# A change to a kernel

A Trainium2 kernel in raw Bass. Each change is traced through the code before it is run; then its result is given, and at the end why.

## The inputs

From the reference program:

~~~python
D_MODEL = 1024
BATCH = 1
SEQ = 1024
DEPTH = 1
HEAD_DIM = 64
HEADS_PER_GROUP = 4
DILATION_GROUPS = ((128, 1), (512, 4), (2048, 16))
N_GROUPS = len(DILATION_GROUPS)
ATTN_WIDTH = N_GROUPS * HEADS_PER_GROUP * HEAD_DIM
ATTN_OUT = HEADS_PER_GROUP * HEAD_DIM
ROPE_THETA = 500000.0
ROPE_DIM = HEAD_DIM // 4
NEG_BIG = -1e30
HYENA_WIDTH = D_MODEL // 2
HYENA_ORDER = 2
HYENA_EMB = 33
HYENA_BANDS = (HYENA_EMB - 1) // 2
HYENA_FILTER_HIDDEN = 64
HYENA_SHORT = 3
HYENA_DECAY_SHORT_PCT = 0.3
HYENA_DECAY_LONG_PCT = 1.5
HYENA_DECAY_TARGET = 1e-2
HYENA_FILTER_INIT = 0.05
PEER_HEADS = 8
PEER_NKEYS = 128
PEER_EXPERTS = PEER_NKEYS * PEER_NKEYS
PEER_KEY_DIM = 128
PEER_TOPK = 16
PEER_CHUNK = 128
N_BRANCH = 2
IN_WIDTH = (HYENA_ORDER + 1) * HYENA_WIDTH + 3 * ATTN_WIDTH + N_BRANCH * D_MODEL
DN_ALPHA = (2.0 * DEPTH) ** 0.25
DN_BETA = (8.0 * DEPTH) ** -0.25
ADA_INIT = 0.2
LN_EPS = 1e-5
kernel_name = 'hybrid_hyena_dilated_attn_peer_encoder'
def setup_inputs(seed: int = 0) -> dict:
    key = jax.random.key(seed)
    ks = jax.random.split(key, 32)
    f32 = jnp.float32
    def nrm(k, shape, scale):
        return jax.random.normal(k, shape, f32) * scale
    L, D, HW, HFH = DEPTH, D_MODEL, HYENA_WIDTH, HYENA_FILTER_HIDDEN
    return {
        'x': nrm(ks[0], (BATCH, SEQ, D), 1.0),
        'c': nrm(ks[1], (BATCH, D), 1.0),
        'positions': jnp.broadcast_to(jnp.arange(SEQ, dtype=jnp.int32)[None, :], (BATCH, SEQ)),
        'w_ada': nrm(ks[2], (L, D, 6 * D), ADA_INIT * D ** -0.5),
        'b_ada': nrm(ks[3], (L, 6 * D), 0.02),
        'w_in': nrm(ks[4], (L, D, IN_WIDTH), D ** -0.5),
        'hy_conv_w': nrm(ks[5], (L, HYENA_SHORT, 3 * HW), HYENA_SHORT ** -0.5),
        'hy_conv_b': nrm(ks[6], (L, 3 * HW), 0.02),
        'hy_f1_w': nrm(ks[7], (L, HYENA_EMB, HFH), HYENA_EMB ** -0.5),
        'hy_f1_b': nrm(ks[8], (L, HFH), 0.1),
        'hy_f1_freq': 1.0 + nrm(ks[9], (L, HFH), 0.01),
        'hy_f2_w': nrm(ks[10], (L, HFH, HFH), HFH ** -0.5),
        'hy_f2_b': nrm(ks[11], (L, HFH), 0.1),
        'hy_f2_freq': 1.0 + nrm(ks[12], (L, HFH), 0.01),
        'hy_f3_w': nrm(ks[13], (L, HFH, 2 * HYENA_ORDER * HW), HYENA_FILTER_INIT * HFH ** -0.5),
        'hy_bias': nrm(ks[14], (L, HYENA_ORDER, HW), 1.0),
        'w_branch_hyena': nrm(ks[15], (L, HW, D), HW ** -0.5),
        'w_branch_attn': nrm(ks[16], (L, ATTN_OUT, D), ATTN_OUT ** -0.5),
        'w_out': nrm(ks[17], (L, D, D), DN_BETA * D ** -0.5),
        'ln1_g': 1.0 + nrm(ks[18], (L, D), 0.01),
        'ln1_b': nrm(ks[19], (L, D), 0.01),
        'peer_wq': nrm(ks[20], (L, D, PEER_HEADS * 2 * PEER_KEY_DIM), D ** -0.5),
        'peer_keys': nrm(ks[21], (L, PEER_HEADS, 2, PEER_NKEYS, PEER_KEY_DIM), PEER_KEY_DIM ** -0.5),
        'peer_u': nrm(ks[22], (L, PEER_EXPERTS, D), D ** -0.5),
        'peer_v': nrm(ks[23], (L, PEER_EXPERTS, D), DN_BETA),
        'ln2_g': 1.0 + nrm(ks[24], (L, D), 0.01),
        'ln2_b': nrm(ks[25], (L, D), 0.01),
    }
def setup_inputs(seed=0):
    import zlib
    import numpy as np
    out = dict(_drawn_inputs(seed))
    spreads = {}
    factors = {'hy_f1_freq': 7.466, 'hy_f2_freq': 7.204, 'ln2_g': 5.715, 'ln2_b': 5.61}
    for name, (base, spread) in spreads.items():
        noise = np.random.default_rng([zlib.crc32(name.encode()), seed]).standard_normal(out[name].shape)
        drawn = base * np.exp(spread * noise) if base else spread * noise
        out[name] = jnp.asarray(drawn.astype(out[name].dtype))
    for name, factor in factors.items():
        out[name] = (out[name] * factor).astype(out[name].dtype)
    return out
~~~

## The kernel

This version passes the check below. Parts that the changes do not touch are left out, as marked.

~~~python
import math
from contextlib import ExitStack
import numpy as np
import concourse.bass as bass
from concourse import mybir
F32 = mybir.dt.float32
F32R = mybir.dt.float32r
F16 = mybir.dt.float16
I32 = mybir.dt.int32
U32 = mybir.dt.uint32
ALU = mybir.AluOpType
ACT = mybir.ActivationFunctionType
# ... lines 13 to 15 left out
D = 1024
KT = D // P
HALF = 512
HW = 512
HEADS = 12
HD = 64
# ... lines 22 to 24 left out
NK = 128
TOPK = 16
ALPHA = 2.0 ** 0.25
EPS = 1e-5
# ... lines 29 to 37 left out
        self.eng, self.sem, self.base, self.n = eng, sem, 0, 0
    def link(self, ins, K=None):
        self.n += 1
        ins.then_inc(self.sem, 1)
        if K is None:
            self.eng.wait_ge(self.sem, self.base + self.n)
        else:
            hold(self.eng, K, self.sem, self.base + self.n)
# ... lines 46 to 63 left out
    def sem(name):
        used.append(nc.alloc_semaphore(name=prefix + name))
        return used[-1]
# ... lines 67 to 77 left out
        chain.link(v.scalar_tensor_tensor(out=x, in0=turns, scalar=-part, in1=x, op0=ALU.mult, op1=ALU.add))
# ... lines 79 to 83 left out
        sem = cleared_sems(nc, ctx, "su_")
# ... lines 85 to 158 left out
def stage_spectra(nc, S, K, T):
    ctx = ExitStack()
    with ctx:
        sb = lambda n, s, d=F32: ctx.enter_context(nc.sbuf_tensor("sp_" + n, s, d))
        sem = cleared_sems(nc, ctx, "sp_")
# ... lines 164 to 195 left out
        def _(pool):
# ... lines 197 to 203 left out
            for o in range(2):
# ... lines 205 to 207 left out
                for lt in range(0, KT, 2):
                    n = o * KT + lt
                    pool.wait_ge(hi_ok, n + 1)
                    nc.gpsimd.tensor_tensor(taps_l[:, :, lt, :], pm[:, lt % 2, :, :], taps_h[:, :, lt, :].bitcast(F32),
                                            ALU.subtract).then_inc(lo_pool, 1)
# ... lines 213 to 215 left out
        def _(pe):
            def finish(third):
                pe.wait_ge(ada_ok, KT * (third + 1))
                for e in range(2):
                    k = 2 * third + e
                    row = k % 3 == 2
# ... lines 222 to 268 left out
        def _(act):
            for o in range(2):
                for lt in range(KT):
# ... lines 272 to 275 left out
                    nc.scalar.activation(taps_h[:, :, lt, :], pm[:, lt % 2, :, :], ACT.Copy).then_inc(hi_ok, 1)
                for q in range(FT):
                    n = o * FT + q
                    for j in range(2):
# ... lines 280 to 282 left out
                        nc.scalar.activation(odd[:, j, :], ps[:, 4 + 2 * j + 1, :], ACT.Copy).then_inc(odd_ok, 1)
# ... lines 284 to 289 left out
        def _(dve):
            v = nc.vector
            ch = Chain(dve, chain_s)
            def ada_step(e):
# ... lines 294 to 298 left out
                else:
                    dve.wait_ge(ada_ok, e)
                    v.scalar_tensor_tensor(out=part, in0=wada[:, e % 2, :], scalar=K["silu"][:, k:k + 1], in1=part,
                                           op0=ALU.mult, op1=ALU.add).then_inc(ada_ok, 1)
            def take(third):
                for e in range(2):
                    k = 2 * third + e
                    dve.wait_ge(ada_mm, k + 1)
                    if k % 3 == 2:
                        row = K["ada_row"][:, k // 3 * 2:k // 3 * 2 + 2, :]
                        v.scalar_tensor_tensor(out=row, in0=ps[:, 2 * e:2 * e + 2, :], scalar=1.0, in1=row,
                                               op0=ALU.add, op1=ALU.add).then_inc(ada_out, 1)
                    else:
                        a = k - (k > 2)
                        col = K["ada_col"][:, a * KT:(a + 1) * KT]
                        v.tensor_tensor(col, ps[:, 2 * e, 0:KT], col, ALU.add).then_inc(ada_out, 1)
            ch.link(v.memset(ones[:, :], 1.0))
            dve.wait_ge(decay_in, 32)
            for o in range(2):
                for lt in range(KT):
# ... lines 319 to 328 left out
                    if lt == 0:
                        ch.n += 1
                        dve.wait_ge(chain_s, ch.n)
                        row = pm[0:1, 0, :, :]
                        ch.link(v.tensor_tensor(row[:, 0, :], row[:, 0, :], row[:, 1, :], ALU.add))
                        ch.link(v.tensor_scalar(row[:, 0, :], row[:, 0, :], 0.5, None, ALU.mult))
                        v.tensor_copy(row[:, 1, :], row[:, 0, :]).then_inc(pm_ok, 1)
                    if lt % 2 == 1:
                        dve.wait_ge(hi_ok, n + 1)
                        v.tensor_tensor(taps_l[:, :, lt, :], pm[:, 1, :, :], taps_h[:, :, lt, :].bitcast(F32),
                                        ALU.subtract).then_inc(lo_dve, 1)
                        ada_step(3 * FT * o + lt // 2)
                for q in range(FT):
# ... lines 342 to 344 left out
                    for j in range(2):
# ... lines 346 to 350 left out
                        if j == 0:
                            v.tensor_tensor(far, even, other, ALU.subtract).then_inc(spec_ok, 1)
                        else:
                            v.tensor_tensor(far, other, even, ALU.subtract).then_inc(spec_ok, 1)
# ... lines 355 to 359 left out
def stage_qkv(nc, S, K, T):
    ctx = ExitStack()
    with ctx:
        sb = lambda n, s, d=F32: ctx.enter_context(nc.sbuf_tensor("pj_" + n, s, d))
        sem = cleared_sems(nc, ctx, "pj_")
# ... lines 365 to 400 left out
        def _(pool):
            for n in range(QN):
# ... lines 403 to 405 left out
                for j in range(PIECES):
# ... lines 407 to 409 left out
                    nc.gpsimd.tensor_tensor(w_l[:, s, ks(j), :], w[:, ks(j), :], w_h[:, s, ks(j), :].bitcast(F32),
                                            ALU.subtract).then_inc(w_ok, 1)
# ... lines 412 to 449 left out
        def _(act):
            for k in range(KT):
                act.wait_ge(u_ok, k + 1)
                nc.scalar.activation(u_h[:, k, :], xk[:, k % XS, :], ACT.Copy).then_inc(u_hi, 1)
            for i in range(QN * KT):
# ... lines 455 to 459 left out
                if i < RN:
                    act.wait_ge(dve_q, i + 1)
                    plain = lambda t: t.rearrange("p (h e) -> p h e", e=HD)[:, :, ROT:HD]
                    nc.scalar.activation(plain(rows[:, s, :]), plain(qps[:, tt % 4, 0:QC]), ACT.Copy).then_inc(act_q, 1)
                else:
                    if i >= RN + 4:
                        act.wait_ge(stored[s], 16 * ((i - RN) // 4))
                    nc.scalar.activation(rows[:, s, :], qps[:, tt % 4, 0:QC], ACT.Copy).then_inc(act_q, 1)
# ... lines 468 to 472 left out
        def _(dve):
# ... lines 474 to 477 left out
            def low(k):
                dve.wait_ge(u_hi, k + 1)
                v.tensor_tensor(u_l[:, k, :], xk[:, k % XS, :], u_h[:, k, :].bitcast(F32), ALU.subtract).then_inc(u_lo, 1)
# ... lines 481 to 491 left out
            for k in range(KT):
                dve.wait_ge(x_in[k % XS], 16 * (k // XS + 1))
                v.tensor_scalar(xk[:, k % XS, :], xk[:, k % XS, :], K["ada_col"][:, KT + k:KT + k + 1],
                                K["ada_col"][:, k:k + 1], ALU.mult, ALU.add).then_inc(u_ok, 1)
# ... lines 496 to 498 left out
            for i in range(RN):
# ... lines 500 to 512 left out
                v.tensor_tensor(dst[:, :, ROPE:ROT], by[0][:, :, ROPE:ROT], by[1][:, :, 0:ROPE], ALU.add).then_inc(rot, 1)
# ... lines 514 to 520 left out
def stage_mix(nc, S, K, T):
    ctx = ExitStack()
    with ctx:
        sb = lambda n, s, d=F32: ctx.enter_context(nc.sbuf_tensor("at_" + n, s, d))
        sem = cleared_sems(nc, ctx, "at_")
# ... lines 526 to 605 left out
        def _(pool):
            for c in range(CM_TILES):
# ... lines 608 to 612 left out
                nc.gpsimd.tensor_tensor(w_l[:, c % 2, :, :], w[:, :, :], w_h[:, c % 2, :, :].bitcast(F32),
                                        ALU.subtract).then_inc(w_ok, 1)
# ... lines 615 to 688 left out
        def _(act):
            def expo(n):
                act.wait_ge(s_ok, n + 1)
                nc.scalar.activation(prob[:, :], prob[:, :], ACT.Exp, bias=top[:, 1:2],
                                     scale=HD ** -0.5, accum_out=den[:, n:n + 1]).then_inc(p_ok, 1)
            def put_c(m):
# ... lines 695 to 702 left out
                if c < HY_TILES:
                    if c >= 3 and h == 0:
                        act.wait_ge(conv_stored[c % 3], 16 * (c // 3))
                    nc.scalar.activation(conv[:, c % 3, cut], cps[:, h, :], ACT.Identity, bias=cb[:, c:c + 1],
                                         scale=cw[:, c, 1:2]).then_inc(mid_ok, 1)
                nc.scalar.activation(out_c[:, s, cut], cps[:, h, :], ACT.Copy).then_inc(c_out, 1)
# ... lines 709 to 711 left out
            def put_y(g):
                r, b = divmod(g, 2)
                act.wait_ge(yt_mm, g + 1)
                nc.scalar.activation(ya[:, :, :].rearrange("p c (b m r) -> p r b c m", b=2, r=4)[:, r, b, :, :],
                                     ytps[:, 0:256].rearrange("p (c m) -> p c m", c=2), ACT.Copy).then_inc(yt_ok, 1)
# ... lines 717 to 720 left out
            for n in range(UNITS):
# ... lines 722 to 724 left out
                nc.scalar.activation(prob_t[:, CUT:], tps[:, CUT:KEYS], ACT.Copy).then_inc(t_act, 1)
# ... lines 726 to 740 left out
        def _(dve):
            v = nc.vector
            def mask_scores(n):
# ... lines 744 to 749 left out
                v.tensor_tensor(prob[:, :], sps[:, 0:KEYS], mask[:, b, :], ALU.add).then_inc(s_used, 1)
# ... lines 751 to 757 left out
            def normalise(n):
                r, b, hs = part(n)
                dve.wait_ge(pv_mm, n + 1)
                v.reciprocal(rden[:, n:n + 1], den[:, n:n + 1]).then_inc(rden_ok, 1)
# ... lines 762 to 765 left out
            def conv_sides(c):
# ... lines 767 to 770 left out
                v.scalar_tensor_tensor(out=out[:, 1:SEQ], in0=out_c[:, s, 0:SEQ - 1], scalar=cw[:, c, 0:1], in1=out[:, 1:SEQ],
                                       op0=ALU.mult, op1=ALU.add).then_inc(side_ok, 1)
                dve.wait_ge(side_ok, c + 1)
                v.scalar_tensor_tensor(out=out[:, 0:SEQ - 1], in0=out_c[:, s, 1:SEQ], scalar=cw[:, c, 2:3], in1=out[:, 0:SEQ - 1],
                                       op0=ALU.mult, op1=ALU.add).then_inc(conv_ok, 1)
# ... lines 776 to 790 left out
def stage_hyena(nc, S, K, T):
    ctx = ExitStack()
    with ctx:
        sb = lambda n, s, d=F32: ctx.enter_context(nc.sbuf_tensor("hy_" + n, s, d))
        sem = cleared_sems(nc, ctx, "hy_")
# ... lines 796 to 844 left out
        def _(pool):
# ... lines 846 to 849 left out
            def y_low(n):
                pool.wait_ge(y_hi, n + 1)
                nc.gpsimd.tensor_tensor(y_l[:, n % FT, :, :], pm[:, :, :], y_h[:, n % FT, :, :].bitcast(F32),
                                        ALU.subtract).then_inc(y_lo, 1)
# ... lines 854 to 932 left out
        def _(act):
            def z_high(o, tt):
                act.wait_ge(tp, o * KT + tt + 1)
                nc.scalar.activation(z_h[:, tt, :], turned(tt), ACT.Copy).then_inc(z_hi, 1)
            for o in range(2):
# ... lines 938 to 942 left out
                for j in range(FT):
# ... lines 944 to 947 left out
                    nc.scalar.activation(odd[:, :, :], ps[:, 4 * s + 2:4 * s + 4, :], ACT.Copy).then_inc(odd_ok, 1)
                    act.wait_ge(y_ok, n + 1)
                    nc.scalar.activation(y_h[:, j, :, :], pm[:, :, :], ACT.Copy).then_inc(y_hi, 1)
# ... lines 951 to 954 left out
        def _(dve):
            v = nc.vector
            ch = Chain(dve, chain_s)
            def z_low(o, tt):
                dve.wait_ge(z_hi, o * KT + tt + 1)
                v.tensor_tensor(z_l[:, tt, :], turned(tt), z_h[:, tt, :].bitcast(F32), ALU.subtract).then_inc(z_lo, 1)
# ... lines 961 to 1009 left out
def stage_merge(nc, S, K, T):
    ctx = ExitStack()
    with ctx:
        sb = lambda n, s, d=F32: ctx.enter_context(nc.sbuf_tensor("me_" + n, s, d))
        sem = cleared_sems(nc, ctx, "me_")
# ... lines 1015 to 1046 left out
        def _(pool):
            pool.sem_inc(w_ok, 2)
            with pool.Fori(0, KT // 2) as i:
                for s in range(2):
                    pool.wait_ge(w_hi, 2 * i + s + 1)
                    nc.gpsimd.tensor_tensor(w_l[:, s, :, :], w[:, s, :, :], w_h[:, s, :, :].bitcast(F32),
                                            ALU.subtract).then_inc(w_ok, 1)
# ... lines 1054 to 1070 left out
        def _(act):
            for c in range(NY):
                if c == NH:
                    act.wait_ge(ya_in, 16)
                nc.scalar.activation(y_h[:, c, :], src[c], ACT.Copy).then_inc(y_hi, 1)
            with act.Fori(0, KT // 2) as i:
                for s in range(2):
# ... lines 1078 to 1080 left out
                    nc.scalar.activation(w_h[:, s, :, :], w[:, s, :, :], ACT.Copy).then_inc(w_hi, 1)
# ... lines 1082 to 1084 left out
                    nc.scalar.activation(K["wo_h"][:, bass.ds(n, 1), :][:, 0, :], wo[:, s, :], ACT.Copy).then_inc(wo_hi, 1)
        @block.vector
        def _(dve):
# ... lines 1088 to 1091 left out
            for c in range(NY):
                dve.wait_ge(y_hi, c + 1)
                v.tensor_tensor(y_l[:, c, :], src[c], y_h[:, c, :].bitcast(F32), ALU.subtract).then_inc(y_lo, 1)
            with dve.Fori(0, KT // 2) as i:
                ch.loop(i, 2 * 3)
                for s in range(2):
# ... lines 1098 to 1106 left out
                    v.tensor_tensor(K["wo_l"][:, bass.ds(n, 1), :][:, 0, :], wo[:, s, :],
                                    K["wo_h"][:, bass.ds(n, 1), :][:, 0, :].bitcast(F32), ALU.subtract).then_inc(wo_lo, 1)
            ch.done(KT // 2)
def layer_norm(nc, ch, K, sq, norm, row, stats, gain, base):
    v = nc.vector
    for h in range(2):
        v.bn_stats(stats[:, 6 * h:6 * h + 6], row[:, h * HALF:(h + 1) * HALF]).then_inc(ch.sem, 1)
        ch.n += 1
    hold(ch.eng, K, ch.sem, ch.base + ch.n)
    v.bn_aggr(stats[:, 12:14], stats[:, 0:12]).then_inc(ch.sem, 1)
    ch.n += 1
    ch.eng.wait_ge(ch.sem, ch.base + ch.n)
    v.tensor_scalar(stats[:, 13:14], stats[:, 13:14], EPS, None, ALU.add).then_inc(sq, 1)
    ch.eng.wait_ge(*norm)
    ch.link(v.reciprocal(stats[:, 15:16], stats[:, 14:15]))
    ch.link(v.scalar_tensor_tensor(out=row, in0=row, scalar=stats[:, 12:13], in1=gain, op0=ALU.subtract, op1=ALU.mult))
    return v.scalar_tensor_tensor(out=row, in0=row, scalar=stats[:, 15:16], in1=base, op0=ALU.mult, op1=ALU.add)
def stage_out(nc, S, K, T):
    ctx = ExitStack()
    with ctx:
        sb = lambda n, s, d=F32: ctx.enter_context(nc.sbuf_tensor("ou_" + n, s, d))
        sem = cleared_sems(nc, ctx, "ou_")
        w_h, w_l = K["wo_h"], K["wo_l"]
        m_h, m_l = sb("m_h", [P, KT, KT, P], F32R), sb("m_l", [P, KT, KT, P], F32R)
        ln = sb("ln", [P, 2, D])
        x, row = sb("x", [P, 2, D]), sb("row", [P, 2, D])
        stats = sb("stats", [P, 16])
# ... lines 1134 to 1138 left out
        x_used, var_ok, root_ok, row_ok, turned, u_ok = (sem(n) for n in ("x_used", "var_ok", "root_ok", "row_ok", "turned", "u_ok"))
# ... lines 1140 to 1143 left out
        def _(sp):
            for n in range(KT):
# ... lines 1146 to 1148 left out
                if n == 1:
                    sp.dma_start(ln[:, :, :], T["ln"][0:2, :].partition_broadcast(P)).then_inc(ln_in, 16)
        @block.gpsimd
        def _(pool):
            for n in range(KT):
                pool.wait_ge(m_hi, n + 1)
                nc.gpsimd.tensor_tensor(m_l[:, n, :, :], K["merged"][:, :, tokens(n)], m_h[:, n, :, :].bitcast(F32),
                                        ALU.subtract).then_inc(m_lo, 1)
        @block.tensor
        def _(pe):
# ... lines 1159 to 1168 left out
            def turn(n):
                s = n % 2
                pe.wait_ge(row_ok, n + 1)
# ... lines 1172 to 1186 left out
        def _(act):
# ... lines 1188 to 1190 left out
            for n in range(KT):
                nc.scalar.activation(m_h[:, n, :, :], K["merged"][:, :, tokens(n)], ACT.Copy).then_inc(m_hi, 1)
            for n in range(KT):
                s = n % 2
                act.wait_ge(var_ok, n + 1)
                nc.scalar.activation(stats[:, 14:15], stats[:, 13:14], ACT.Sqrt).then_inc(root_ok, 1)
                act.wait_ge(row_ok, n + 1)
                act.dma_start(rows(S["x1"], n), row[:, s, :]).then_inc(stored[s], 16)
                act.wait_ge(turned, n + 3)
                for k in range(KT):
                    last = nc.scalar.activation(K["u2"][:, k, tokens(n)],
                                                tps[:, 2 * s + k // 4, (k % 4) * P:(k % 4 + 1) * P], ACT.Identity,
                                                bias=K["ada_col"][:, 2 * KT + k:2 * KT + k + 1],
                                                scale=K["ada_col"][:, 3 * KT + k:3 * KT + k + 1])
# ... lines 1205 to 1208 left out
        def _(dve):
# ... lines 1210 to 1213 left out
            for n in range(KT):
# ... lines 1215 to 1224 left out
                layer_norm(nc, ch, K, var_ok, (root_ok, n + 1), r, stats, ln[:, 0, :], ln[:, 1, :]).then_inc(row_ok, 1)
def stage_query(nc, S, K, T):
    ctx = ExitStack()
    with ctx:
        sb = lambda n, s, d=F32: ctx.enter_context(nc.sbuf_tensor("qu_" + n, s, d))
        sem = lambda n: ctx.enter_context(nc.semaphore("qu_" + n))
# ... lines 1231 to 1252 left out
        def _(pool):
            pool.sem_inc(w_ok, 2)
            with pool.Fori(0, HP // 2) as i:
                for s in range(2):
                    pool.wait_ge(w_hi, 2 * i + s + 1)
                    nc.gpsimd.tensor_tensor(w_l[:, s, :, :], w[:, s, :, :], w_h[:, s, :, :].bitcast(F32),
                                            ALU.subtract).then_inc(w_ok, 1)
# ... lines 1260 to 1301 left out
        def _(act):
# ... lines 1303 to 1306 left out
            for k in range(KT):
                nc.scalar.activation(u_h[:, k, :], K["u2"][:, k, :], ACT.Copy).then_inc(u_hi, 1)
            def high(s, n, i):
                act.wait_ge(w_in[s], 16 * (i + 1))
                act.wait_ge(mm, 2 * n + 2)
                nc.scalar.activation(w_h[:, s, :, :], w[:, s, :, :], ACT.Copy).then_inc(w_hi, 1)
            def take(s, n):
                act.wait_ge(mm, 2 * n + 5)
                act.wait_ge(s_mm, n + 1)
                nc.scalar.activation(q[:, s, 0:HALF], qps[:, 2 * s, :], ACT.Copy).then_inc(q_act, 1)
            def put(s, n, i):
                hold(act, K, s_mm, n + 3)
                act.wait_ge(stored[s], 16 * (i + 1))
                nc.scalar.activation(sc[:, s, 0:4, :], sps[:, 2 * s, :].rearrange("p (a k) -> p a k", k=NK),
                                     ACT.Copy).then_inc(s_act, 1)
# ... lines 1322 to 1347 left out
        def _(dve):
# ... lines 1349 to 1351 left out
            for k in range(KT):
                dve.wait_ge(u_hi, k + 1)
                v.tensor_tensor(u_l[:, k, :], K["u2"][:, k, :], u_h[:, k, :].bitcast(F32), ALU.subtract).then_inc(u_lo, 1)
# ... lines 1355 to 1379 left out
GATHERED = 2
# ... lines 1381 to 1385 left out
CANDS = sum((hi - lo) * n for lo, hi, n in BLOCKS_C)
# ... lines 1387 to 1393 left out
def stage_select(nc, S, K, T):
    ctx = ExitStack()
    with ctx:
        sb = lambda n, s, d=F32: ctx.enter_context(nc.sbuf_tensor("se_" + n, s, d))
        sem = lambda n: ctx.enter_context(nc.semaphore("se_" + n))
# ... lines 1399 to 1457 left out
        def _(pool):
            def low(n):
                pool.wait_ge(ut_hi, n + 1)
                nc.gpsimd.tensor_tensor(ut_l[:, n % 2, :, :], ut[:, n % 2, :, :], ut_h[:, n % 2, :, :].bitcast(F32),
                                        ALU.subtract).then_inc(ut_ok, 1)
# ... lines 1463 to 1501 left out
        def _(act):
            def split(a):
                act.wait_ge(ut_in[a % 2], 16 * (a // 2 + 1))
                if a >= 2:
                    act.wait_ge(a_mm, 2 * a - 2)
                nc.scalar.activation(ut_h[:, a % 2, :, :], ut[:, a % 2, :, :], ACT.Copy).then_inc(ut_hi, 1)
            def tokens(n):
                for c in range(AT):
                    a = AT * n + c
                    slot = a % 2
                    split(a + 1)
# ... lines 1513 to 1527 left out
            def put_picks(n):
                act.wait_ge(t_mm, n + 1 - GATHERED)
                nc.scalar.activation(K["sel"][:, :, (n - GATHERED) * P:(n - GATHERED + 1) * P],
                                     tps[:, :].rearrange("p (a t) -> p a t", t=P), ACT.Copy).then_inc(t_ok, 1)
            split(0)
# ... lines 1533 to 1539 left out
        def _(dve):
# ... lines 1541 to 1568 left out
            def tokens(n):
# ... lines 1570 to 1587 left out
                v.tensor_tensor(kd[:, :, :, :], kt[:, :, 1:, :], kt[:, :, :TOPK, :], ALU.subtract)
                halves = kv[:, :, :].rearrange("p (h two) k -> p h two k", two=2)
                at = 0
                for lo, hi, width in BLOCKS_C:
                    wide = [P, PH, hi - lo, width]
                    last = v.tensor_tensor(cand[:, :, at:at + (hi - lo) * width].rearrange("p h (a b) -> p h a b", b=width),
                                           halves[:, :, 0, lo:hi].unsqueeze(3).to_broadcast(wide),
                                           halves[:, :, 1, 0:width].unsqueeze(2).to_broadcast(wide), ALU.add)
# ... lines 1596 to 1600 left out
                v.tensor_tensor(e[:, :, :], cv[:, :, :], first, ALU.subtract).then_inc(e_in, 1)
# ... lines 1602 to 1612 left out
                ch.link(v.tensor_tensor(within[:, 0, :], within[:, 0, :], within[:, 1, :], ALU.add))
                ch.link(v.tensor_tensor(by_rank(places[:, 1, :]), by_head(within[:, 0, :]), by_head(within[:, 2, :]), ALU.add))
# ... lines 1615 to 1623 left out
                while width > 1:
                    ch.link(v.tensor_tensor(hit[:, :, 0:width, :], hit[:, :, 0:width, :], hit[:, :, width:2 * width, :], ALU.add))
# ... lines 1626 to 1628 left out
                ch.link(v.tensor_tensor(sel[:, s, 0:2, :], hit[:, :, 0, :], hit[:, :, 1, :], ALU.add))
                dots(len(todo))
                if not dense:
                    ch.link(v.tensor_scalar(whole[:, :], sel[:, s, 0, :], float(NK), None, ALU.mult))
                    ch.link(v.tensor_tensor(K["pick"][:, n, :], whole[:, :], sel[:, s, 1, :], ALU.add))
                    v.sem_inc(pick_ok, 1)
            def shares(n):
                dve.wait_ge(e_ok, n + 1)
                ch.link(v.tensor_reduce(tot[:, 0, :], e[:, :, :], AX, ALU.add))
                ch.link(v.reciprocal(tot[:, 1, :], tot[:, 0, :]))
# ... lines 1639 to 1646 left out
GATE_SCALE = 2.0 ** 15
def stage_gates(nc, S, K, T):
    ctx = ExitStack()
    with ctx:
        sb = lambda n, s, d=F32: ctx.enter_context(nc.sbuf_tensor("ga_" + n, s, d))
        sem = lambda n: ctx.enter_context(nc.semaphore("ga_" + n))
# ... lines 1653 to 1668 left out
        chain_s, f_ok, mm, act_out = (sem(n) for n in ("chain", "f_ok", "mm", "act_out"))
# ... lines 1670 to 1691 left out
        def _(sp):
# ... lines 1693 to 1695 left out
            with sp.Fori(0, BESIDE // 2 - 1) as i:
# ... lines 1697 to 1709 left out
        def _(pe):
            pe.sem_inc(mm, 4)
            pe.sem_inc(a_mm, 4)
            for i in range(TURNS):
                for q in range(TILES):
# ... lines 1715 to 1717 left out
                    for h in range(2):
# ... lines 1719 to 1724 left out
                        for b in (todo[:-1], todo[-1:])[h]:
                            m, e = GROUPS * i + b, b % 4
                            pe.wait_ge(f_ok, m + 1)
# ... lines 1728 to 1734 left out
        def _(act):
# ... lines 1736 to 1739 left out
            def split(s, n, i):
                act.wait_ge(ut_in[s], 16 * (i + 1))
                act.wait_ge(a_mm, 2 * n + 2)
                nc.scalar.activation(ut_h[:, s, :, :], ut[:, s, :, :], ACT.Copy).then_inc(ut_hi, 1)
            def scatter_out(m):
                hold(act, K, mm, m + 5)
                block, b = m // BLOCK, m % BLOCK
                nc.scalar.activation(wide[block % 2][:, :, b * G:(b + 1) * G],
                                     ps[:, m % 4, :].rearrange("p (t i) -> p i t", i=NK), ACT.Copy,
                                     scale=1.0 / GATE_SCALE).then_inc(act_out, 1)
# ... lines 1750 to 1755 left out
            def weigh(m):
                act.wait_ge(hot_ok, m + 1)
                b = m % 4
                for part in (1, 0):
                    for t in BY_ACT:
                        at = m * G + t
                        last = nc.scalar.activation(first[:, b, part, t, :], first[:, b, 0, t, :], ACT.Copy,
                                                    scale=gs[:, part, at:at + 1])
                last.then_inc(f_ok, 1)
# ... lines 1765 to 1769 left out
            for n in range(BESIDE):
                i, q, a = n // TILES, n % TILES, n % 2
                split(1 - a, n + 1, n // 2)
# ... lines 1773 to 1800 left out
        def _(dve):
# ... lines 1802 to 1809 left out
            ch.link(v.tensor_tensor(gs[:, 1, :], gs[:, 1, :], gs[:, 0, :], ALU.subtract))
            v.sem_inc(shares_ok, 1)
            def one_hot(m, b):
                dve.wait_ge(mm, m + 1)
                for t in range(G):
                    at = slice(m * G + t, m * G + t + 1)
                    v.tensor_scalar(second[:, b, t, :], iota[:, :], K["sel"][:, 1, at], None, ALU.is_equal)
                    if t in BY_ACT:
                        last = v.tensor_scalar(first[:, b, 0, t, :], iota[:, :], K["sel"][:, 0, at], None, ALU.is_equal)
                        continue
# ... lines 1820 to 1830 left out
            def low(s, n):
                dve.wait_ge(ut_hi, n)
                v.tensor_tensor(ut_l[:, s, :, :], ut[:, s, :, :], ut_h[:, s, :, :].bitcast(F32),
                                ALU.subtract).then_inc(ut_ok, 1)
# ... lines 1835 to 1841 left out
def stage_values(nc, S, K, T, out):
    ctx = ExitStack()
    with ctx:
        sb = lambda n, s, d=F32: ctx.enter_context(nc.sbuf_tensor("va_" + n, s, d))
        sem = lambda n: ctx.enter_context(nc.semaphore("va_" + n))
        sums = K["sums"]
        GT = 4
        NG = NK // GT
        BODY = NG - 2
        vt, wt, c = sb("vt", [P, 2, D]), sb("wt", [P, 2, DENSE]), sb("c", [P, 2, DENSE])
        vt_h, vt_l = sb("vt_h", [P, 2, GT, D], F32R), sb("vt_l", [P, 2, GT, D], F32R)
        c_h, c_l = sb("c_h", [P, 2, GT, DENSE], F32R), sb("c_l", [P, 2, GT, DENSE], F32R)
        got = sb("rows", [P, SLOTS_G, D])
        coef = sb("coef", [P, GATHERED, PICKS])
        x1, mix = sb("x1", [P, 2, D]), sb("mix", [P, D])
        stats = sb("stats", [P, KT, 16])
        ln = vt
        fps = ctx.enter_context(nc.psum_tensor("va_fps", [P, 8, HALF], F32))
        pair = lambda n: [sem(f"{n}{k}") for k in range(2)]
        c_in, wt_in, vt_in, x1_in = pair("c_in"), pair("wt_in"), pair("vt_in"), pair("x1_in")
        vt_hi, vt_ok, c_ok, c_hi, c_lo, f_mm, f_ok = (sem(n) for n in ("vt_hi", "vt_ok", "c_ok", "c_hi", "c_lo", "f_mm", "f_ok"))
# ... lines 1863 to 1868 stand in the diff
        rows = lambda t, n: t.rearrange("(a p) n -> a p n", p=P)[n]
        half = lambda h: slice(h * HALF, (h + 1) * HALF)
        vrows = T["vtab"].rearrange("i j d -> (i j) d")
# ... lines 1872 to 1877 stand in the diff
            return fps[:, 2 * pair:2 * pair + 2, :]
        @block.sync
        def _(sp):
            for n in range(2):
                sp.dma_start(c[:, n, :], S["ahead"][n]).then_inc(c_in[n], 16)
                sp.dma_start(vt[:, n, :], T["vtab"][n]).then_inc(vt_in[n], 16)
            sp.wait_ge(K["last_gates"][0], 16)
            for n in range(2):
                sp.dma_start(wt[:, n, :], S["gates"][n]).then_inc(wt_in[n], 16)
            def load(s, n):
                sp.wait_ge(c_lo, n + 1)
                sp.dma_start(c[:, s, :], S["ahead"][bass.ds(n, 1)][0]).then_inc(c_in[s], 16)
                sp.dma_start(wt[:, s, :], S["gates"][bass.ds(n, 1)][0]).then_inc(wt_in[s], 16)
                sp.wait_ge(vt_ok, n + 1)
# ... lines 1892 to 1898 stand in the diff
                load(n % 2, n)
            sp.wait_ge(K["last_gates"][2], 16)
            with sp.Fori(4, NK // 2 - 1) as i:
                for s in range(2):
                    load(s, 2 * i + s)
            for n in range(4):
                load_x1(n)
            for n in range(2):
                load(n, NK - 2 + n)
                load_x1(4 + n)
# ... lines 1909 to 1915 stand in the diff
        def _(pool):
            pool.sem_inc(row_used, SLOTS_G)
            pool.wait_ge(c_lo, 4)
# ... lines 1919 to 1924 stand in the diff
            def part(s, t, tt, h, first, last, into=None):
                return product3(nc, banks(tt if into is None else into)[:, h, :],
                                (c_h[:, s, t, tt * P:(tt + 1) * P], c_l[:, s, t, tt * P:(tt + 1) * P]),
                                (vt_h[:, s, t, half(h)], vt_l[:, s, t, half(h)]), first, last)
            def passing(s, g, j):
                pe.wait_ge(f_ok, STAY * g + j + 1)
                for h in range(2):
                    for t in range(GT):
                        last = part(s, t, STAY + j, h, t == 0, t == GT - 1)
                return last.then_inc(f_mm, 1)
            def staying(s, tt, last_group):
                for h in range(2):
                    for t in range(GT):
                        last = part(s, t, tt, h, False, last_group and t == GT - 1)
                return last
            def ready(g):
                pe.wait_ge(vt_ok, GT * g + GT + 2)
                pe.wait_ge(c_lo, GT * g + GT + 2)
            def group(s, g):
                ready(g)
                for j in range(STAY):
# ... lines 1946 to 1948 left out
            pe.wait_ge(f_ok, 1)
            for t in range(GT):
                pe.wait_ge(vt_ok, t + 3)
                pe.wait_ge(c_lo, t + 3)
                for tt in [STAY] + list(range(STAY - 1)):
                    for h in range(2):
                        last = part(0, t, tt, h, t == 0, tt == STAY and t == GT - 1)
                    if tt == STAY and t == GT - 1:
                        last.then_inc(f_mm, 1)
            for h in range(2):
                passing(0, 0, h + 1)
                for t in range(GT):
                    last = part(0, t, STAY - 1, h, t == 0, False)
            last.then_inc(group_mm, 1)
            group(1, 1)
            with pe.Fori(1, BODY // 2) as i:
                for s in range(2):
                    group(s, 2 * i + s)
            ready(BODY)
            pe.wait_ge(f_ok, STAY * BODY + 1)
            for h in range(2):
                for t in range(GT):
                    part(0, t, STAY, h, t == 0, False)
            for tt in range(STAY):
                staying(0, tt, False)
            ready(BODY + 1)
            def both(tt, into):
                for h in range(2):
                    for s in range(2):
                        for t in range(GT):
                            last = part(s, t, tt, h, s == 0 and t == 0, s == 1 and t == GT - 1, into)
                return last
            staying(1, STAY, True).then_inc(done_mm, 1)
            staying(1, 0, True).then_inc(done_mm, 1)
            pe.wait_ge(done_ok, 1)
            both(STAY + 1, STAY).then_inc(done_mm, 1)
            staying(1, 1, True).then_inc(done_mm, 1)
            pe.wait_ge(done_ok, 2)
            both(STAY + 2, 0).then_inc(done_mm, 1)
            staying(1, 2, True).then_inc(done_mm, 1)
        @block.scalar
        def _(act):
            nc.scalar.activation(coef[:, :, :], K["dots"][:, :, :], ACT.Gelu).then_inc(gelu_ok, 1)
            def split(s, g, t):
                n = GT * g + t
                act.wait_ge(group_mm, g + 1)
                act.wait_ge(vt_in[t % 2], GT // 2 * 16 * g + 16 * (t // 2 + 1))
                nc.scalar.activation(vt_h[:, s, t, :], vt[:, t % 2, :], ACT.Copy).then_inc(vt_hi, 1)
                act.wait_ge(c_ok, n + 1)
                nc.scalar.activation(c_h[:, s, t, :], c[:, t % 2, :], ACT.Copy).then_inc(c_hi, 1)
            with act.Fori(0, NG // 2) as i:
                for s in range(2):
                    for t in range(GT):
# ... lines 2002 to 2010 stand in the diff
            ch = Chain(dve, chain_s)
            dve.sem_inc(c_lo, 2)
            dve.sem_inc(vt_ok, 2)
            dve.sem_inc(f_ok, 1)
            def coefficients(g, t):
                r = t % 2
                count = GT // 2 * 16 * g + 16 * (t // 2 + 1)
                dve.wait_ge(c_in[r], count)
                dve.wait_ge(wt_in[r], count)
                v.tensor_tensor(c[:, r, :], c[:, r, :], wt[:, r, :], ALU.mult).then_inc(c_ok, 1)
            def coef_low(s, g, t):
                dve.wait_ge(c_hi, GT * g + t + 1)
                v.tensor_tensor(c_l[:, s, t, :], c[:, t % 2, :], c_h[:, s, t, :].bitcast(F32), ALU.subtract).then_inc(c_lo, 1)
            def value_low(s, g, t):
                dve.wait_ge(vt_hi, GT * g + t + 1)
                v.tensor_tensor(vt_l[:, s, t, :], vt[:, t % 2, :], vt_h[:, s, t, :].bitcast(F32), ALU.subtract).then_inc(vt_ok, 1)
            def wide_banks(tt):
                return banks(tt).rearrange("p a b -> p (a b)")
            def add_sums(g, j):
                hold(dve, K, f_mm, STAY * g + j + 1)
                row = sums[:, GATHERED + STAY + j, :]
                v.tensor_tensor(row, row, wide_banks(STAY), ALU.add).then_inc(f_ok, 1)
            def first_sums(j):
                dve.wait_ge(f_mm, j + 1)
                v.tensor_copy(sums[:, GATHERED + STAY + j, :], wide_banks(STAY)).then_inc(f_ok, 1)
            def take_row(q):
# ... lines 2037 to 2039 left out
                if q < GATHERED:
                    v.tensor_scalar(sums[:, n, :], got[:, k, :], share, None, ALU.mult).then_inc(row_used, 1)
                    return
                hold(dve, K, row_used, q - GATHERED + 1 + SLOTS_G)
                v.scalar_tensor_tensor(out=sums[:, n, :], in0=got[:, k, :], scalar=share, in1=sums[:, n, :],
                                       op0=ALU.mult, op1=ALU.add).then_inc(row_used, 1)
            def rows_of(g):
                return EDGE_ROWS.get(g, 9)
            def turn(s, g, add):
                start, count = sum(rows_of(b) for b in range(g)), rows_of(g)
                def take_rows(place):
                    for j in range(count * place // (GT + 1), count * (place + 1) // (GT + 1)):
                        take_row(start + j)
                for t in range(GT):
# ... lines 2054 to 2057 left out
                    if t == 0:
                        add(0)
                    if t == 2:
                        add(1)
                take_rows(GT)
                add(2)
            EDGE_ROWS = {0: 4, 1: 8, BODY - 2: 6, BODY - 1: 4}
            assert sum(rows_of(g) for g in range(BODY)) == GATHERED * PICKS
            dve.wait_ge(gelu_ok, 1)
            ch.link(v.tensor_tensor(coef[:, :, :], coef[:, :, :], K["share"][:, :, :], ALU.mult))
            for t in range(GT):
                coefficients(0, t)
                coef_low(0, 0, t)
                value_low(0, 0, t)
            for k in range(3):
                dve.wait_ge(K["last_gates"][k], 16)
            turn(0, 0, first_sums)
            for g in range(1, BODY - 2):
                turn(g % 2, g, lambda j: add_sums(g, j))
            gate2 = K["ada_row"][:, 2:4, :].rearrange("p a b -> p (a b)")
# ... lines 2078 to 2091 stand in the diff
            for t in range(GT):
                coefficients(NG - 1, t)
                residual(t)
                coef_low(1, NG - 1, t)
                value_low(1, NG - 1, t)
            hold(dve, K, row_used, GATHERED * PICKS + SLOTS_G)
# ... lines 2098 to 2103 stand in the diff
                if tt >= 0:
                    hold(dve, K, done_mm, n - GATHERED + 1)
# ... lines 2106 to 2112 stand in the diff
        S[name] = nc.dram_tensor("scratch_" + name, shape, dt, kind="Internal").ap()
    dram("spec", (2, KT, P, 2, HW))
    dram("cm", (CM_TILES, P, SEQ))
    dram("v", (SEQ, QKV // 3))
    dram("ya", (P, 2, SEQ))
    dram("x1", (SEQ, D))
    dram("scores", (KT, P, 2 * PH, NK))
    dram("gates", (NK, NK, DENSE))
    dram("ahead", (NK, P, DENSE))
    ctx = ExitStack()
    with ctx:
        K = {}
# ... lines 2125 to 2147 left out
        K["merged"] = K["u2"] = K["sums"] = K["big"]
# ... lines 2149 to 2173 left out
def layouts(x, c, positions, w_ada, b_ada, w_in, hy_conv_w, hy_conv_b, hy_f1_w, hy_f1_b, hy_f1_freq,
# ... lines 2175 to 2214 left out
    return {
# ... lines 2216 to 2238 left out
        "ln": np.stack([ln1_g[0], ln1_b[0], ln2_g[0], ln2_b[0]]),
# ... lines 2240 to 2258 left out
~~~

## The check

Each version is built for the chip and then run in the instruction-level simulator with its race detector on. The run must end, and the outputs must be finite and agree with the reference within bounds. A version can fail by a data race, a semaphore race, a deadlock, NaN or inf, wrong values, a read of memory that it has not written, or a refusal by the build. The simulator fills memory that was never written with NaN and refuses most reads of bytes that still belong to an earlier tile.

## Change 1, to the kernel above

~~~diff
--- before.py
+++ after.py
@@ -1863,6 +1863,7 @@
         group_mm, done_mm, done_ok = (sem(n) for n in ("group_mm", "done_mm", "done_ok"))
         ln_in, x1_used, var_ok, root_ok, row_ok, stored, chain_s = (sem(n) for n in (
             "ln_in", "x1_used", "var_ok", "root_ok", "row_ok", "stored", "chain"))
+        stay_ok, gain_ok, scaled_ok, last_ok = (sem(n) for n in ("stay_ok", "gain_ok", "scaled_ok", "last_ok"))
         gelu_ok, row_used = sem("gelu_ok"), sem("row_used")
         got_in = [sem(f"got_in{k}") for k in range(SLOTS_G)]
         block = ctx.enter_context(nc.Block())
@@ -1872,6 +1873,7 @@
         STAY = DT // 2
         FINAL = [STAY, 0, STAY + 1, 1, STAY + 2, 2]
         order = [GATHERED + tt for tt in FINAL] + list(range(GATHERED))
+        STAYS = [GATHERED <= t < GATHERED + STAY for t in order]
         last_order = list(range(GATHERED)) + [GATHERED + tt for tt in FINAL]
         def banks(tt):
             pair = tt if tt < STAY else STAY
@@ -1892,7 +1894,11 @@
                 sp.dma_start(vt[:, s, :], T["vtab"][bass.ds(n, 1)][0]).then_inc(vt_in[s], 16)
             def load_x1(n):
                 if n >= 2:
-                    sp.wait_ge(x1_used, n - 1)
+                    by_act = sum(STAYS[:n - 1])
+                    if by_act:
+                        sp.wait_ge(stay_ok, by_act)
+                    if n - 1 - by_act:
+                        sp.wait_ge(x1_used, n - 1 - by_act)
                 sp.dma_start(x1[:, n % 2, :], rows(S["x1"], order[n])).then_inc(x1_in[n % 2], 16)
             sp.wait_ge(K["last_gates"][1], 16)
             for n in range(2, 8):
@@ -1909,7 +1915,10 @@
             for n in range(6, KT):
                 load_x1(n)
             for n in range(KT):
-                sp.wait_ge(row_ok, n + 1)
+                if n < KT - 1:
+                    sp.wait_ge(row_ok, n + 1)
+                else:
+                    sp.wait_ge(last_ok, 1)
                 sp.dma_start(rows(out[0], last_order[n]), sums[:, last_order[n], :]).then_inc(stored, 16)
             sp.wait_ge(stored, 16 * KT)
         @block.gpsimd
@@ -1919,6 +1928,10 @@
             for q in range(GATHERED * PICKS):
                 pool.wait_ge(row_used, q + 1)
                 nc.gpsimd.indirect_dma_start(got[:, q % SLOTS_G, :], None, vrows, picked(K, q)).then_inc(got_in[q % SLOTS_G], 16)
+            for n in range(KT - 1):
+                pool.wait_ge(scaled_ok, n + 1)
+                row = sums[:, last_order[n], :]
+                nc.gpsimd.tensor_tensor(row, row, ln[:, 1, :], ALU.add).then_inc(row_ok, 1)
         @block.tensor
         def _(pe):
             pe.sem_inc(group_mm, 2)
@@ -2002,9 +2015,19 @@
                         split(s, 2 * i + s, t)
             act.wait_ge(vt_ok, NK + 2)
             act.dma_start(ln[:, :, :], T["ln"][2:4, :].partition_broadcast(P)).then_inc(ln_in, 16)
+            for k in range(KT):
+                if STAYS[k]:
+                    act.wait_ge(x1_in[k % 2], 16 * (k // 2 + 1))
+                    nc.scalar.activation(sums[:, order[k], :], x1[:, k % 2, :], ACT.Copy, scale=ALPHA).then_inc(stay_ok, 1)
+            def scale_row(n):
+                act.wait_ge(gain_ok, n + 1)
+                row = sums[:, last_order[n], :]
+                nc.scalar.activation(row, row, ACT.Copy, scale=stats[:, n, 15:16]).then_inc(scaled_ok, 1)
             for n in range(KT):
                 act.wait_ge(var_ok, n + 1)
                 nc.scalar.activation(stats[:, n, 14:15], stats[:, n, 13:14], ACT.Sqrt).then_inc(root_ok, 1)
+                if n < KT - 1:
+                    scale_row(n)
         @block.vector
         def _(dve):
             v = nc.vector
@@ -2078,14 +2101,12 @@
             def residual(k):
                 r, tt = sums[:, order[k], :], order[k] - GATHERED
                 if 0 <= tt < STAY:
-                    dve.wait_ge(x1_in[k % 2], 16 * (k // 2 + 1))
-                    ch.link(v.tensor_scalar(r, x1[:, k % 2, :], ALPHA, None, ALU.mult))
-                else:
-                    if tt >= STAY:
-                        dve.wait_ge(f_ok, 1 + STAY * (BODY - 1) + tt - STAY + 1)
-                    ch.link(v.tensor_tensor(r, r, gate2, ALU.mult))
-                    dve.wait_ge(x1_in[k % 2], 16 * (k // 2 + 1))
-                    ch.link(v.scalar_tensor_tensor(out=r, in0=x1[:, k % 2, :], scalar=ALPHA, in1=r, op0=ALU.mult, op1=ALU.add))
+                    return
+                if tt >= STAY:
+                    dve.wait_ge(f_ok, 1 + STAY * (BODY - 1) + tt - STAY + 1)
+                ch.link(v.tensor_tensor(r, r, gate2, ALU.mult))
+                dve.wait_ge(x1_in[k % 2], 16 * (k // 2 + 1))
+                ch.link(v.scalar_tensor_tensor(out=r, in0=x1[:, k % 2, :], scalar=ALPHA, in1=r, op0=ALU.mult, op1=ALU.add))
                 v.sem_inc(x1_used, 1)
             turn(0, BODY - 2, lambda j: add_sums(BODY - 2, j))
             turn(1, BODY - 1, lambda j: add_sums(BODY - 1, j))
@@ -2098,6 +2119,7 @@
             for k in range(GT, KT):
                 residual(k)
             dve.wait_ge(ln_in, 16)
+            dve.wait_ge(stay_ok, STAY)
             for n in range(KT):
                 tt = last_order[n] - GATHERED
                 r = sums[:, last_order[n], :]
@@ -2106,7 +2128,20 @@
                     ch.link(v.tensor_tensor(mix[:, :], wide_banks(0 if n == KT - 2 else tt), gate2, ALU.mult))
                     v.sem_inc(done_ok, 1)
                     ch.link(v.tensor_tensor(r, r, mix[:, :], ALU.add))
-                layer_norm(nc, ch, K, var_ok, (root_ok, n + 1), r, stats[:, n, :], ln[:, 0, :], ln[:, 1, :]).then_inc(row_ok, 1)
+                st = stats[:, n, :]
+                for h in range(2):
+                    last = v.bn_stats(st[:, 6 * h:6 * h + 6], r[:, half(h)])
+                ch.link(last)
+                ch.link(v.bn_aggr(st[:, 12:14], st[:, 0:12]))
+                v.tensor_scalar(st[:, 13:14], st[:, 13:14], EPS, None, ALU.add).then_inc(var_ok, 1)
+                dve.wait_ge(root_ok, n + 1)
+                v.reciprocal(st[:, 15:16], st[:, 14:15])
+                centred = v.scalar_tensor_tensor(out=r, in0=r, scalar=st[:, 12:13], in1=ln[:, 0, :], op0=ALU.subtract, op1=ALU.mult)
+                if n < KT - 1:
+                    centred.then_inc(gain_ok, 1)
+                    continue
+                ch.link(centred)
+                v.scalar_tensor_tensor(out=r, in0=r, scalar=st[:, 15:16], in1=ln[:, 1, :], op0=ALU.mult, op1=ALU.add).then_inc(last_ok, 1)
 def build(nc, T, out, stages=None):
     S = {}
     def dram(name, shape, dt=F32):
~~~

### Trace

1. The diff, hunk by hunk.
- Hunk 1 adds four semaphores: `stay_ok`, `gain_ok`, `scaled_ok`, `last_ok`.
- Hunk 2 adds `STAYS`, a list of flags over `order`.
- Hunk 3 changes the SP waits in `load_x1`: part of the `x1_used` count becomes a `stay_ok` count. It guards the two slots of `x1`.
- Hunk 4 makes the last output store wait on `last_ok` in place of `row_ok`.
- Hunk 5 gives Pool seven in-place adds of `ln[:, 1, :]` on rows of `sums`, each incrementing `row_ok`.
- Hunk 6 gives ACT the staying rows' residual (`x1` to `sums`, scale ALPHA, `stay_ok`) after its `vt_ok` wait, and `scale_row` after each Sqrt but the last.
- Hunk 7 makes DVE's `residual` return at once for staying rows.
- Hunk 8 adds a DVE wait on `stay_ok` at STAY.
- Hunk 9 opens up `layer_norm` inline: bn_stats, bn_aggr, reciprocal and centring, then `gain_ok`, or the complete last row with `last_ok`.

2. Values for the new lists. `FINAL = [STAY, 0, STAY + 1, 1, STAY + 2, 2]` has six entries and GATHERED is 2, which with the two gathered tiles makes the KT = 8 rows. So STAY is 3. `order` is 5, 2, 6, 3, 7, 4, 0, 1. `STAYS` tests 2 <= t < 5 and gives F, T, F, T, F, T, F, F. Its sum is 3, which matches `dve.wait_ge(stay_ok, STAY)`.

3. Hunk 3 by hand, for each `load_x1(n)` with n >= 2.
- n = 2: `STAYS[:1]` sums to 0, so it waits `x1_used` 1.
- n = 3: `STAYS[:2]` sums to 1, so it waits `stay_ok` 1 and `x1_used` 1.
- n = 4: 1 and 2. n = 5: 2 and 2. n = 6: 2 and 3. n = 7: 3 and 3.

The slot's previous occupant is n - 2, and the first n - 1 entries are all counted, so reuse of `x1` slots is safe. The counts are correct as counts. The open question is when `stay_ok` can rise relative to where SP waits for it.

4. Where SP stands at `load_x1(3)`. The SP order is: `with sp.Fori(4, NK // 2 - 1)`, whose last trip is i = 62 and whose last load is n = 125; then `for n in range(4): load_x1(n)`; only then `for n in range(2): load(n, NK - 2 + n)`, which fetches chunks 126 and 127 of `c`, `wt` and `vt`. So `load_x1(3)`, with its wait for `stay_ok` >= 1, precedes the DMAs of chunks 126 and 127 in SP program order. SP's `wait_ge` stops its stream there until the value is reached.

5. Who raises `stay_ok`? The only printed increment is in ACT's `nc.scalar.activation(sums[:, order[k], :], x1[:, k % 2, :], ACT.Copy, scale=ALPHA).then_inc(stay_ok, 1)`. It stands after the whole `Fori` of `split` and after `act.wait_ge(vt_ok, NK + 2)`. There are two obstacles on the way to it.
- The last trip of that `Fori` has i = 15, s = 1, so g = 31. `split` for t = 2 waits `act.wait_ge(vt_in[t % 2], GT // 2 * 16 * g + 16 * (t // 2 + 1))`, which is `vt_in[0]` at 32 * 31 + 32 = 1024, that is 64 transfers into slot 0. Chunks 0, 2, ..., 124 give 63 transfers, or 1008. The 64th is chunk 126.
- `vt_ok` starts at 2 through `dve.sem_inc(vt_ok, 2)`, and each `value_low` adds one, so 130 needs the `value_low` of chunks 126 and 127 as well.

Each obstacle alone needs chunk 126, which SP has not issued.

6. Could chunk 126 be issued by someone else, or the early prologue cover it? `vt` is filled by SP's first `for n in range(2)`, by `load` for n in 2..7, by the `Fori` for 8..125, and by the final two calls. Each chunk is loaded once, so slot 0 stays at 1008 until `load(0, NK - 2)`. The printed lines offer no other writer to `vt_in`.

7. Could the wait at n = 3 pass by an earlier value of `stay_ok`? The semaphore is new, and no `sem_inc(stay_ok, ...)` appears on any engine, in contrast to `c_lo`, `vt_ok`, `f_ok`, `mm` and others that are primed. It is 0 until ACT's k = 1 activation. The cycle is therefore: SP at `load_x1(3)` waits on `stay_ok`; ACT at `split` for chunk 126 waits on `vt_in[0]`; that DMA sits behind SP's wait.

8. Did the earlier code avoid this by its placing? It waited `x1_used` 2 there. DVE ran `residual(1)` in the final `for t in range(GT)` loop at t = 1, after `coefficients(NG - 1, 1)`, which needs only chunk 125. So `x1_used` reached 2 with chunk 126 still unissued, and SP went on. Hunk 7 makes `residual(1)` return with nothing, and its work moves behind ACT's `vt_ok` wait. That move closes the loop.

9. DVE in the new version: t = 0 runs `coefficients(31, 0)` and `residual(0)`, giving `x1_used` 1, so `load_x1(2)` passes. At t = 1 the residual returns. At t = 2 `coefficients(31, 2)` waits for `c_in[0]` at 32 * 31 + 32 = 1024, again chunk 126. DVE stops there, PE stops at `ready(BODY + 1)`, and Pool stops once `scaled_ok` is awaited. No engine has a way forward.

10. Remaining places, briefly.
- In hunk 9 the first `bn_stats` carries no increment, and `ch.link(last)` waits only for the second. The PSUM page of the Trainium skill calls VectorE's queue strict FIFO, so the second's completion stands behind the first's.
- The reciprocal has no link, but `centred` reads column 12, not 15; ACT reads column 15 only after `gain_ok`, which is raised by the later `centred`.
- Column 12 is ordered by the link on `bn_aggr`. Sqrt writes column 14 before `root_ok`.

11. Hunks 4 and 5: Pool's add works on SBUF only, so the rule that GpSimd cannot touch PSUM is kept. `ln` arrives under `ln_in`, awaited by DVE before the first `gain_ok`, and `gain_ok` to `scaled_ok` carries that order to Pool. Pool gives 7 increments of `row_ok`, and SP asks for at most 7, then `last_ok` 1. ACT's `scale=stats[:, n, 15:16]` is a `[P, 1]` pointer operand, legal on ScalarE. These would hold if execution reached them.

12. Weighing. The cycle SP `load_x1(3)` → `stay_ok` → ACT → chunk 126 → SP does not depend on timing: it is met on every schedule, with no alternative source for any of its three edges. Nothing earlier in this stage changes its accesses, and the later rewritten norm code is never reached. The total number of semaphores cannot be formed from the printed lines, so a shortage is only a remote possibility. The forecast is a run that stops with SP, ACT and DVE waiting for ever.

Verdict before the run: it deadlocks (chance of passing: 2 in 100).

### Result

The version deadlocked.

~~~text
DeadlockException: Deadlock detected!
simulate(): machine quiescent with 13 timeline(s) still parked — deadlock:
  Core 0: SP waits for ACT, ACT waits for SP.
  The program has branches, so an instruction said to be still to come may never run.
  Core 0: SP is stuck at I-27885 (EventSemaphore, just before kernel.py:1902): va_stay_ok (Sem193) is 0 and must be >= 1. ACT I-29994 (Activation, kernel.py:2021) would add 1, but comes 10 instructions after I-29977, where ACT is stuck; 2 more instructions would add to it.
  Core 0: ACT is stuck at I-29977 (Activation, kernel.py:2009): va_vt_in0 (Sem172) is 1008 and must be >= 1024. SP I-27891 (DMACopy, kernel.py:1894) would add 16,
~~~

## Trying a fix

Steps 4 to 8 found this fault. SP's stop at line 1902 is `load_x1(3)`, with `va_stay_ok` 0 against 1; ACT's line 2009 is `split` with `va_vt_in0` 1008 against 1024. The cut message still names SP's line 1894 as adding 16. Chunks 126 and 127 must precede every `stay_ok` wait.

~~~diff
--- before.py
+++ after.py
@@ -1908,10 +1908,9 @@
                 for s in range(2):
                     load(s, 2 * i + s)
-            for n in range(4):
+            for n in range(3):
                 load_x1(n)
             for n in range(2):
                 load(n, NK - 2 + n)
-                load_x1(4 + n)
-            for n in range(6, KT):
+            for n in range(3, KT):
                 load_x1(n)
             for n in range(KT):
~~~

`load_x1(2)` needs only `x1_used` 1, from `residual(0)`, and it supplies `residual(2)`. Chunks 126 and 127 need `c_lo` and `vt_ok` at 127 and 128, which DVE reaches with chunk 125. ACT can then reach `vt_ok` 130 and raise `stay_ok`; the later `x1` waits, up to 3 and 3, follow in order. Slot guards are unchanged. The risk left is a race or wrong value in the rewritten norm, which the deadlock hid; its orders appear complete. Chance of passing: 88 in 100.

The patched version passed the check.

The run confirms that issuing chunks 126 and 127 before `load_x1(3)` breaks the cycle, and that the norm code behind it passes the check; the patched version was not run on a chip. The patch cures the fault and keeps all of change 1. It gives up the early place of `load_x1(3)`, which stood ahead of chunks 126 and 127, and of `load_x1(4)`, which stood ahead of chunk 127. No other place needed mending for the check.

## Why change 1 failed

A wait holds every later instruction of its stream, so the increment it awaits must not depend on any of them. The rule comes from the code's in-order streams. Before change 1, DVE's `residual(1)` raised the awaited count with chunk 125.

A chip would hang as well: the cycle lies in the program's own waits, and the Trainium skill's hang-debugging page lists unsatisfiable semaphore waits as a cause.

The trace in hindsight. The verdict before the run was right. Steps 4 and 5 decided it, and step 7 closed the escape of a primed `stay_ok`; all three hold.

Step 10 is an inference: it takes completion order from "strict FIFO", while the VectorE page of the Trainium skill warns that the DRAIN does not make a same-engine read-after-write safe, and reports that a semaphore or one intervening VectorE instruction removed the stale reads it measured. Those lines stand unchanged in the patched version, so the checker accepts them; for a chip this stays open. The semaphore supply doubted in step 12 is settled, since the run reached this stage.

To carry over. When a wait, or the increment it awaits, is moved, list everything that must finish before the awaited increment, on whichever engine, and check that none of it is issued behind the wait, for example at the last trips of a prefetch loop.
